# A change to a kernel

A Trainium2 kernel in raw Bass. Each change is traced through the code before it is run; then its result is given, and at the end why.

## The inputs

From the reference program:

~~~python
D_MODEL = 1024
BATCH = 1
SEQ = 1024
DEPTH = 2
N_HEADS_A = 8
HEAD_DIM_A = 64
ROT_DIM = HEAD_DIM_A // 4
ROPE_THETA = 500000.0
DILATED_BRANCHES = ((128, 1), (512, 4), (2048, 16))
N_HEADS_B = 4
DV_B = 128
DK_B = DV_B // 2
GATE_RANK = 16
GATE_TAU = 16.0
GLA_CHUNK = 64
D_SGU = D_MODEL
N_GROUPS_C = 8
GROUP_C = D_SGU // N_GROUPS_C
SGU_CHUNK = 128
D_FF = 2816
CONV_W = 3
A_WIDTH = N_HEADS_A * HEAD_DIM_A
B_QK = N_HEADS_B * DK_B
B_V = N_HEADS_B * DV_B
AB_SPLITS = (A_WIDTH, A_WIDTH, A_WIDTH, B_QK, B_QK, B_V, B_V, GATE_RANK)
W_IN_AB = 3 * A_WIDTH + 2 * B_QK + 2 * B_V + GATE_RANK
NEG = -1e30
EPS = 1e-6
kernel_name = 'hybrid_dilated_gla_sgu_convffn'
_drawn_inputs = setup_inputs
def setup_inputs(seed: int = 0) -> dict:
    key = jax.random.key(seed)
    ks = jax.random.split(key, 24)
    f32 = jnp.float32
    n_even = (DEPTH + 1) // 2
    n_odd = DEPTH // 2
    out_scale = (2 * DEPTH) ** -0.5
    def normal(k, shape, scale):
        return jax.random.normal(k, shape, f32) * scale
    def gain(k, shape):
        return 1.0 + 0.02 * jax.random.normal(k, shape, f32)
    x = normal(ks[0], (BATCH, SEQ, D_MODEL), 1.0)
    positions = (jnp.arange(SEQ, dtype=jnp.int32)[None, :]
                 + jax.random.randint(ks[1], (BATCH, 1), 0, 4096, dtype=jnp.int32))
    return {
        'x': x,
        'positions': positions,
        'norm_mix': gain(ks[2], (DEPTH, D_MODEL)),
        'norm_ffn': gain(ks[3], (DEPTH, D_MODEL)),
        'w_in_ab': normal(ks[4], (n_even, D_MODEL, W_IN_AB), D_MODEL ** -0.5),
        'w_gate_up': normal(ks[5], (n_even, GATE_RANK, B_QK), GATE_RANK ** -0.5),
        'b_gate_up': normal(ks[6], (n_even, B_QK), 0.1),
        'g_out_b': gain(ks[7], (n_even, DV_B)),
        'w_out_ab': normal(ks[8], (n_even, D_MODEL, D_MODEL), D_MODEL ** -0.5 * out_scale),
        'w_in_c': normal(ks[9], (n_odd, D_MODEL, 2 * D_SGU), D_MODEL ** -0.5),
        'g_sgu': gain(ks[10], (n_odd, D_SGU)),
        'w_spatial': normal(ks[11], (n_odd, N_GROUPS_C, SGU_CHUNK, SGU_CHUNK), SGU_CHUNK ** -0.5),
        'b_spatial': 1.0 + normal(ks[12], (n_odd, N_GROUPS_C, SGU_CHUNK), 0.05),
        'w_out_c': normal(ks[13], (n_odd, D_SGU, D_MODEL), D_SGU ** -0.5 * out_scale),
        'w_up': normal(ks[14], (DEPTH, D_MODEL, 2 * D_FF), D_MODEL ** -0.5),
        'conv_w': normal(ks[15], (DEPTH, CONV_W, 2 * D_FF), CONV_W ** -0.5),
        'conv_b': normal(ks[16], (DEPTH, 2 * D_FF), 0.01),
        'w_down': normal(ks[17], (DEPTH, D_FF, D_MODEL), D_FF ** -0.5 * out_scale),
        'norm_final': gain(ks[18], (D_MODEL,)),
    }
def setup_inputs(seed=0):
    import zlib
    import numpy as np
    out = dict(_drawn_inputs(seed))
    spreads = {}
    factors = {'norm_mix': 4.26,
     'norm_ffn': 5.096,
     'b_gate_up': 5.397,
     'g_out_b': 8.0,
     'g_sgu': 8.0,
     'b_spatial': 3.925,
     'conv_b': 8.0,
     'norm_final': 2.896}
    for name, (base, spread) in spreads.items():
        noise = np.random.default_rng([zlib.crc32(name.encode()), seed]).standard_normal(out[name].shape)
        drawn = base * np.exp(spread * noise) if base else spread * noise
        out[name] = jnp.asarray(drawn.astype(out[name].dtype))
    for name, factor in factors.items():
        out[name] = (out[name] * factor).astype(out[name].dtype)
    return out
~~~

## The kernel

This version passes the check below. Parts that the changes do not touch are left out, as marked.

~~~python
from collections import namedtuple
from contextlib import ExitStack
import numpy as np
import concourse.bass as bass
from concourse import mybir
F32 = mybir.dt.float32
F32R = mybir.dt.float32r
I32 = mybir.dt.int32
U32 = mybir.dt.uint32
ALU = mybir.AluOpType
ACT = mybir.ActivationFunctionType
P = 128
# ... lines 13 to 63 left out
def build(nc, xT, pos, consts, logmul, gains, wgu, bgu, wgl, w_in, w_out, w_u, w_v, w_outc, wsT, bsp,
          w_up, w_dn, conv, outT):
    with ExitStack() as ctx:
# ... lines 67 to 131 left out
        wgl_raw = sb("wgl_raw", 188, [P, KT, 16])
# ... lines 133 to 153 left out
        s_wglr = sem("w_gl_loaded")
# ... lines 155 to 287 left out
            return w_pair[pair_buffer(p)].rearrange("p t (j e c) -> p t e j c", e=2, c=P)
        def pair_loaded(F, p):
            return past(F.raw[pair_buffer(p)], 16 * (1 if p == 0 else (p - 1) // 2 + 2 if p % 2 else p // 2))
        def sums_of(p):
            return w_sum1 if p == 1 else w_sum
        def last_bank(h):
            return ps[:, 4 + h, 0:QUARTER if h else HALF]
        def use_tile(n):
            return d_early[n] if n < 4 else d_ring[(n - 4) % 8]
        def raw_loaded(F, kind, k):
            n = USES.index((kind, k))
            return past(F.draw[n % 8], raw_count(n + 1, n % 8))
        def summed(F, kind, k):
            return past(F.dsum, SUMS.index((kind, k)) + 1)
        def split_count(t):
            return t + 1 + min(max(t - D6 * NBLK + 1, 0), NBLK)
        def pair_at(t):
            i, s = t // NBLK, t % NBLK
            return NBLK - 1 - s if i == D3 else s
        def step_source(t):
            i, k = t // NBLK, pair_at(t)
            if i in (D2, D1, D4):
                return use_tile(USES.index(((2, 1, 0, 0, 4)[i], k)))
            return chain_b[:, k] if i == D7 else chain_a[:, k]
        def tile_done(h, k):
            return max(n for n, (_, m, _, half, _) in enumerate(ADDS) if half == h and m <= k < m + 2) + 1
        class Csem:
            def __init__(self):
                self.slot = sem("c_v_weight_slot_used")
                self.vf = sem("c_v_gelu")
                self.vsq = sem("c_v_squares")
                self.rn = sem("c_rstd_rows")
                self.rnf = sem("c_rstd_rows_taken")
                self.t = sem("c_tiny_steps")
                self.ta = sem("c_tiny_act")
                self.vn = sem("c_v_normed")
                self.ws = sem("c_spatial_masked")
                self.ready = sem("c_result_ready")
                self.free = sem("c_result_taken")
                self.u = sem("c_u_gelu")
                self.gated = sem("c_gated")
                self.used = sem("c_operand_used")
        C = Csem()
        class LastSem:
            def __init__(self, h):
                if h:
                    self.added = sem(f"last{h}_added")
                else:
                    self.weighted = sem("last0_weighted")
                self.sum = sem(f"last{h}_summed")
                self.step = sem(f"last{h}_vector_steps")
                self.guess = sem(f"last{h}_ln_exp")
                self.out = sem(f"last{h}_out")
        L = [LastSem(0), LastSem(1), LastSem(2)]
        class HalfNorm:
            def __init__(self):
                self.hi = sem("c_norm_hi")
                self.lo = sem("c_norm_lo")
        CN = HalfNorm()
        LAST = (slice(0, HALF), slice(HALF, S))
        QUARTER = HALF // 2
        GROUPS = (slice(0, HALF), slice(HALF, HALF + QUARTER), slice(HALF + QUARTER, S))
        s_rope_v = sem("rope_vector_steps")
        s_rope_a = sem("rope_scalar_steps")
        V_BANKS = (4, 5, 6, 0, 1, 2)
        WO_SLOT = (0, 1, 2, 3, 0, 1, 0, 1)
        SLOT = (3, 2, 0, 1)
        CU_SLOT = (3, 2)
        WOC_SLOT = (0, 1)
        R_A = 6 * NBP
        R_WO = R_A + 3 * NHP
        R_F0 = R_WO + KT
        R_V = R_F0
        R_CU = R_V + 2 * ST
        R_WOC = R_CU + KT
        R_F1 = R_WOC + KT
        block = ctx.enter_context(nc.Block())
        @block.sync
        def _(sp):
            def plain(n, src):
# ... lines 368 to 373 stand in the diff
                    plain(N_B, w_in[KB])
            sp.dma_start(cst[:], consts).then_inc(s_tab, 16)
            sp.dma_start(cw[:], conv).then_inc(s_tab, 16)
            sp.dma_start(pos_i[:], pos.partition_broadcast(P)).then_inc(s_tab, 16)
            sp.dma_start(lmul[:], logmul).then_inc(s_tab, 16)
            sp.wait_ge(s_setup, 2)
            sp.dma_start(wgu_sb[0:16, :], wgu).then_inc(s_tab, 16)
            sp.dma_start(wgu_sb[32:48, :], wgu).then_inc(s_tab, 16)
            sp.dma_start(wgu_sb[48:49, :], bgu).then_inc(s_tab, 16)
            for bp in range(NBP):
                for t, blk in enumerate((KB + bp, QB + bp, VB + 2 * bp, VB + 2 * bp + 1, RB + 2 * bp, RB + 2 * bp + 1)):
                    if bp + t:
                        plain(N_B + 6 * bp + t, w_in[blk])
            for hp in range(NHP):
                for t, blk in enumerate((VA + hp, KA + hp, QA + hp)):
                    plain(N_A + 3 * hp + t, w_in[blk])
            for m in range(KT):
                plain(N_WO + m, w_out[m])
            def ffn(F, layer, base, prev):
                def pair(p, s_free, count):
                    sp.wait_ge(s_free, count)
                    sp.dma_start(w_pair[pair_buffer(p)][:], w_up[layer, 2 * p:2 * p + 2].rearrange("t p n -> p t n")
                                 ).then_inc(F.raw[pair_buffer(p)].sem, 16)
                def keep(p):
                    sp.wait_ge(*past(F.gated, p + 1))
                    sp.dma_start(g_dram[layer][p], gst[:, p % 2, :]).then_inc(F.kept[p % 2].sem, 16)
                def load_w(dst, block, k, done):
                    m, e = block
                    sp.dma_start(dst[:, 0, :], w_dn[layer, 2 * k + e, :, m * HALF:(m + 1) * HALF]).then_inc(done.sem, 16)
                def load_g(dst, block, k, done):
                    e, h = block
                    sp.wait_ge(*past(F.kept[e], 16 * (k + 1)))
                    sp.dma_start(dst[:, 1, :], g_dram[layer][2 * k + e, :, h * HALF:(h + 1) * HALF]).then_inc(done.sem, 16)
                def use(n):
                    kind, k = USES[n]
                    if kind == 5:
                        load_w(chain_a[:, k], A21, k, F.dfa[k])
                        load_g(chain_a[:, k], G11, k, F.dfa[k])
                    if kind == 7:
                        if k >= 4:
                            sp.wait_ge(*summed(F, 7, k - 4))
                        load_w(chain_b[:, k], A11, k, F.dfb[k % 4])
                        load_g(chain_b[:, k], G22, k, F.dfb[k % 4])
                    if n >= 12:
                        was, j = USES[n - 8]
                        if was in (2, 1, 4):
                            sp.wait_ge(*past(F.dlo, split_count({2: D2, 1: D1, 4: D4}[was] * NBLK + j)))
                        else:
                            sp.wait_ge(*summed(F, was, j))
                    w, g = RAW[kind]
                    load_w(use_tile(n), w, k, F.draw[n % 8])
                    if g is not None:
                        load_g(use_tile(n), g, k, F.draw[n % 8])
                def last_g(k):
                    sp.wait_ge(*summed(F, 4, k))
                    load_g(chain_a[:, k], G22, k, F.dfa[k])
                pair(0, s_wsplit, base)
                for m in range(KT):
                    sp.wait_ge(prev.added, m + 1)
                    sp.dma_start(x_dram[layer][m], x[:, m, :]).then_inc(s_x[m], 16)
                    if m == KT - 2:
                        pair(1, *past(F.wlo, 2))
                pair(2, *past(F.wlo, lows(1, GC)))
                for p in range(FT - 2):
                    if p + 3 < FT:
                        pair(p + 3, *past(F.wlo, lows(p + 1, GD)))
                    keep(p)
                sp.wait_ge(*past(F.wlo, lows(FT - 1, GD)))
                sp.wait_ge(*past(F.prod, products(FT - 1, P1)))
                for n in range(4):
                    use(n)
                keep(FT - 2)
                sp.wait_ge(*past(F.prod, products(FT - 1, P4)))
                for n in range(4, 8):
                    use(n)
                keep(FT - 1)
                for n in range(8, len(USES)):
                    use(n)
                    kind, k = USES[n - 8]
                    if kind == 4:
                        last_g(k)
                    if n == 14:
                        for i in range(2):
                            sp.wait_ge(*past(F.kept[i], 16 * (FT // 2)))
                    if 14 <= n < 18 or 40 <= n < 44:
                        m = n - 14 if n < 18 else n - 36
                        sp.dma_start(x[:, m, :], x_dram[layer][m]).then_inc(s_x[m], 16)
            ffn(f0, 0, N_F0, WO)
            for t in range(8):
                if t < 2:
                    sp.wait_ge(*past(f0.dlo, split_count(D3 * NBLK + 1)))
                plain(N_V + t, w_v[t])
                if t == 3:
                    sp.wait_ge(*past(f0.dk, STEPS))
                    sp.dma_start(bspb[:], bsp.partition_broadcast(P)).then_inc(s_cmx, 16)
                    sp.dma_start(wst[:], wsT).then_inc(s_cmx, 16)
# ... lines 470 to 474 left out
            for h, cols in enumerate(GROUPS):
                for i, k in enumerate(HALF_TILES[min(h, 1)]):
                    if h < 2 or i % 2 == 0:
                        sp.wait_ge(L[h].out, i + 1)
                        sp.dma_start(outT[k][:, cols], x[:, k, cols]).then_inc(s_out, 16)
            sp.wait_ge(s_out, 16 * 3 * KT)
        @block.gpsimd
        def _(pool):
# ... lines 483 to 496 left out
            pool.wait_ge(s_wglr, 16)
            pool.memset(wgl_both[:, :, 16:32].bitcast(F32), 0.0).then_inc(s_wgl, 1)
            pool.tensor_scalar(wgl_both[:, :, 0:16], wgl_raw[:], 1.0, None, ALU.mult).then_inc(s_whi, 1)
            pool.wait_ge(s_whi, 1)
            pool.tensor_tensor(wgl_both[:, :, 32:48], wgl_raw[:], wgl_both[:, :, 0:16].bitcast(F32), ALU.subtract
# ... lines 502 to 1693 left out
            for m in range(2, KT - 1):
                c_scale(8 + m, m)
                c_gate(m)
            for k in range(KT - 1):
                split_low(WOC, k, k)
            c_scale(8 + KT - 1, KT - 1)
            c_gate(KT - 1)
            split_low(WOC, KT - 1, KT - 1)
            residual(WOC, R_WOC, norms[3], f1, 1)
            ffn(f1, 1, norms[3], norms[4], True)
            def last_add(q, m):
                cols = GROUPS[1 + q]
                dve.wait_ge(*past(f1.dres, 4 * q + m + 1))
                dve.wait_ge(*past(f1.xadd, 9 + m // 2))
                dve.tensor_tensor(x[:, m, cols], x[:, m, cols], ps[:, m, q * QUARTER:(q + 1) * QUARTER], ALU.add
                                  ).then_inc(L[1 + q].added, 1)
            def last_accumulate(q, m):
                cols = GROUPS[1 + q]
                dve.wait_ge(*past(f1.hsq[1], 4 + 4 * q + m + 1))
                dve.wait_ge(*past(f1.hacc[1], 3 + 3 * q + m if m else 3))
                dve.tensor_tensor(acc[:, cols], acc[:, cols], sq[:, m % 2, cols], ALU.add).then_inc(f1.hacc[1].sem, 1)
            def last_refine(h):
                v, t, y = sq[:, 0, GROUPS[h]], sq[:, 1, GROUPS[h]], rstd[:, GROUPS[h]]
                dve.wait_ge(L[h].guess, 1)
                dve.scalar_tensor_tensor(t, last_bank(h), D * EPS, y, ALU.add, ALU.mult).then_inc(L[h].step, 1)
                dve.wait_ge(L[h].step, 1)
                dve.scalar_tensor_tensor(v, t, -0.5 / D, y, ALU.mult, ALU.mult).then_inc(L[h].step, 1)
                dve.wait_ge(L[h].step, 2)
                dve.scalar_tensor_tensor(y, v, 1.5, y, ALU.add, ALU.mult).then_inc(L[h].step, 1)
                dve.wait_ge(L[h].step, 3)
            def last_scale(h, items):
                cols = GROUPS[h]
                for i in items:
                    k = HALF_TILES[min(h, 1)][i]
                    if h == 0:
                        dve.wait_ge(L[0].weighted, i + 1)
                        dve.tensor_tensor(x[:, k, cols], x[:, k, cols], rstd[:, cols], ALU.mult).then_inc(L[h].out, 1)
                    else:
                        dve.scalar_tensor_tensor(x[:, k, cols], x[:, k, cols], gain[:, G_FIN + k:G_FIN + k + 1],
                                                 rstd[:, cols], ALU.mult, ALU.mult).then_inc(L[h].out, 1)
            for i in range(4):
                half_accumulate(f1, 1, i)
            last_add(0, 0)
            last_accumulate(0, 0)
            last_refine(0)
            last_add(0, 1)
            last_add(0, 2)
            last_accumulate(0, 1)
            last_scale(0, range(1))
            last_accumulate(0, 2)
            last_add(0, 3)
            last_scale(0, range(1, 3))
            last_add(1, 0)
            last_scale(0, range(3, 4))
            last_accumulate(1, 0)
            last_add(1, 1)
            last_scale(0, range(4, 5))
            last_accumulate(1, 1)
            last_scale(0, range(5, 6))
            last_add(1, 2)
            last_refine(1)
            last_accumulate(1, 2)
            last_add(1, 3)
            last_scale(0, range(6, KT))
            last_scale(1, range(2))
            last_refine(2)
            last_scale(1, range(2, KT))
            last_scale(2, range(KT))
        @block.scalar
        def _(act):
            def guess(norm):
                act.wait_ge(*past(norm.var, 1))
                act.activation(rstd[:], sq[:, 0, :], ACT.Ln).then_inc(norm.ln.sem, 1)
                act.wait_ge(*past(norm.ln, 1))
                act.activation(rstd[:], rstd[:], ACT.Exp, scale=-0.5).then_inc(norm.exp.sem, 1)
            def high(norm, k):
                act.activation(act_hi[:, k, :], x[:, k, :], ACT.Copy, scale=gain[:, norm.col + k:norm.col + k + 1]
                               ).then_inc(norm.hi.sem, 1)
            def square(norm, k):
                if k >= 3:
# ... lines 1774 to 1780 stand in the diff
                act.wait_ge(s_x[k], 16)
                high(norms[0], k)
            for k in range(KT):
                square(norms[0], k)
            guess(norms[0])
            def b_gate_exps(bp):
                act.wait_ge(*b_taken(b_index("g", bp)))
                act.activation(b_e[:], b_e[:], ACT.Exp).then_inc(B.e, 1)
                act.wait_ge(B.e, 6 * bp + 1)
                act.activation(b_e[:], b_e[:], ACT.Ln, bias=1.0).then_inc(B.e, 1)
            def b_exps(bp):
                act.wait_ge(B.dec, 6 * bp + 1)
                act.activation(b_e[:], b_e[:], ACT.Exp).then_inc(B.e, 1)
                act.wait_ge(B.dec, 6 * bp + 3)
                act.activation(b_v[:], b_e[:], ACT.Exp).then_inc(B.e, 1)
                act.wait_ge(B.e, 6 * bp + 4)
                act.activation(b_e[:], b_e[:], ACT.Exp, scale=-1.0).then_inc(B.e, 1)
                act.activation(b_cum[:], b_cum[:], ACT.Exp).then_inc(B.e, 1)
            def b_silu(bp, h):
                act.wait_ge(*b_taken(b_index("r", bp, h)))
                r = oT[:, 4 + 2 * bp + h, :]
                act.activation(r, r, ACT.Silu).then_inc(B.silu, 1)
            def b_square(bp, h):
                act.wait_ge(*b_taken(b_index("o", bp, h)))
                act.activation((b_v if h == 0 else b_att)[:], (b_k if h == 0 else b_q)[bp][:], ACT.Square
                               ).then_inc(B.osq[h], 1)
            def b_guess(bp, h):
                act.wait_ge(*b_taken(b_index("ss", bp, h)))
                y = out_guess(bp, h)
                act.activation(y, out_variance(h), ACT.Ln).then_inc(B.oe[h], 1)
            def b_root(bp, h):
                y = out_guess(bp, h)
                act.wait_ge(B.oe[h], 2 * bp + 1)
                act.activation(y, y, ACT.Exp, scale=-0.5).then_inc(B.oe[h], 1)
            b_gate_exps(0)
            b_exps(0)
            b_silu(0, 0)
            b_silu(0, 1)
            b_square(0, 0)
            b_square(0, 1)
            act.wait_ge(s_rope_v, 10)
            act.activation(ropeS[:], r_a[:], ACT.Sin).then_inc(s_rope_a, 1)
            act.activation(r_r[:], r_a[:], ACT.Sin, scale=0.5).then_inc(s_rope_a, 1)
            act.wait_ge(s_rope_a, 2)
            act.activation(ropeC[:], r_r[:], ACT.Square).then_inc(s_rope_a, 1)
            act.wait_ge(s_rope_a, 3)
            act.activation(ropeC[:], ropeC[:], ACT.Identity, scale=-2.0, bias=1.0).then_inc(s_rope_a, 1)
            b_gate_exps(1)
            b_guess(0, 0)
            b_guess(0, 1)
            b_root(0, 0)
            b_root(0, 1)
            b_exps(1)
            b_silu(1, 0)
            b_silu(1, 1)
            def take_vn(hp, h):
                act.wait_ge(A.vt, 2 * hp + h + 1)
                if hp >= 2:
                    act.wait_ge(A.pv, 16 * (hp - 1))
                act.activation(a_vn[hp % 2][:, 4 * h:4 * h + 4, :].rearrange("p a b -> p (a b)"), ps[:, h, :], ACT.Copy
                               ).then_inc(A.vn, 1)
            def exp(U):
                keys = (unit(U)[1] + 1) * P
                act.wait_ge(A.max, U + 1)
                if U >= 4:
                    act.wait_ge(A.rl, U - 3)
                act.activation(a_s[:, U % 3, 0:keys], a_s[:, U % 3, 0:keys], ACT.Exp, scale=-1.0,
                               bias=tiny[:, 8 + U % 4:9 + U % 4], accum_out=tiny[:, 12 + U % 4:13 + U % 4]
                               ).then_inc(A.e, 1)
            def take(U, gi):
                n = min(4, unit(U)[1] + 1 - 4 * gi)
                act.wait_ge(A.pt, groups_before(U) + gi + 1)
                if U >= 2:
                    act.wait_ge(A.pv, U - 1)
                act.activation(a_pt[:, U % 2, 4 * gi * P:(4 * gi + n) * P], ps[:, 6, 0:n * P], ACT.Copy).then_inc(A.ptf, 1)
            def split_high(O, k):
                src = oT[:, k, :] if O is WO else vs[:, k, :, :].rearrange("p a b -> p (a b)")
                act.activation(act_hi[:, k, :], src, ACT.Copy).then_inc(O.hi, 1)
            take_vn(0, 0)
            take_vn(0, 1)
# ... lines 1861 to 2114 left out
def kernel(x, positions, norm_mix, norm_ffn, w_in_ab, w_gate_up, b_gate_up, g_out_b, w_out_ab, w_in_c, g_sgu,
# ... lines 2116 to 2133 left out
    arrays = {
# ... lines 2135 to 2141 left out
        "wgl": w_in_ab[:, 3072:].reshape(KT, P, 16).transpose(1, 0, 2).reshape(P, KT * 16),
# ... lines 2143 to 2161 left out
~~~

## The check

Each version is built for the chip and then run in the instruction-level simulator with its race detector on. The run must end, and the outputs must be finite and agree with the reference within bounds. A version can fail by a data race, a semaphore race, a deadlock, NaN or inf, wrong values, a read of memory that it has not written, or a refusal by the build. The simulator fills memory that was never written with NaN and refuses most reads of bytes that still belong to an earlier tile. The race detector takes semaphore waits and drains, with what follows from them, as order. Queue order serves between TensorE's matmuls and transposes, except in the row-tile case below; on another engine it does not order a compute instruction's write after an earlier compute instruction's read, whatever the distance. It also counts as data races, when nothing orders them, two engines on one PSUM bank and 32-partition quadrant, reads included; two matmuls from different row tiles of one tiling mode into one bank and quadrant; and two Pool instructions in which different Q7 cores both read or both write the same 16 partitions, the cores being counted from each operand's start partition. A wait on an engine's compute instruction covers its earlier compute instructions. Most reads of SBUF or PSUM bytes last written under another tensor's name are refused, padding included.

## Change 1, to the kernel above

~~~diff
--- before.py
+++ after.py
@@ -368,6 +368,7 @@
                 if n >= 2:
                     sp.wait_ge(s_wsplit, n - 1)
                 sp.dma_start(w_raw[:, n % 2, :], src).then_inc(s_wdma[n % 2], 16)
+            sp.dma_start(wgl_raw[:], wgl.rearrange("p (k n) -> p k n", n=16)).then_inc(s_wglr, 16)
             for k in range(KT):
                 sp.dma_start(x[:, k, :], xT[k]).then_inc(s_x[k], 16)
                 if k == 0:
@@ -1774,7 +1775,6 @@
                     act.wait_ge(*past(norm.acc, k - 2))
                 act.activation(sq[:, k % 2, :] if k else acc[:], x[:, k, :], ACT.Square).then_inc(norm.sq.sem, 1)
             act.dma_start(gain[:], gains).then_inc(s_cst, 16)
-            act.dma_start(wgl_raw[:], wgl.rearrange("p (k n) -> p k n", n=16)).then_inc(s_wglr, 16)
             act.wait_ge(s_cst, 16)
             act.activation(tiny[:, 60:61], gain[:, 0:1], ACT.Copy).then_inc(s_preload, 1)
             for k in range(KT):
~~~

### Trace

1. The hunks, in order.
 - Hunk 1, sync queue: adds `sp.dma_start(wgl_raw[:], wgl.rearrange("p (k n) -> p k n", n=16)).then_inc(s_wglr, 16)` after the definition of `plain` and before the `x` loop. It touches `wgl_raw` (`[P, KT, 16]`), DRAM `wgl`, and semaphore `s_wglr`.
 - Hunk 2, scalar queue: removes the same `dma_start` between the `gain` load and `act.wait_ge(s_cst, 16)`. Same buffer, same semaphore.

2. Scope of the added line. It stands at the indentation of `for k in range(KT):`, hence in the body of `_(sp)` and not inside `plain`. `plain` is called many times; had the line been in it, `s_wglr` would rise repeatedly. In the diff the line follows the `sp.dma_start(w_raw[...])` line but is indented by 12 spaces against 16, so it runs once. `s_wglr` ends at 16 as before.

3. Operands. The host array is `w_in_ab[:, 3072:].reshape(KT, P, 16).transpose(1, 0, 2).reshape(P, KT * 16)`, shape [128, 128] with KT = 1024/128 = 8. The rearrange gives [128, 8, 16], equal to `wgl_raw`. Is the sync queue a legal issuer? The Trainium skill's DMA page gives plain loads to SP or ACT alike, both HWDGE; casts and accumulates need GpSimd. The same expression on ACT involved no cast unless SP differs, and both are the same kind of queue. The outermost dim is 128 on both sides, so k = 16 engines, with 8 rows of 16 elements per partition: few descriptors, far below 65,535. Closed.

4. Name resolution. `wgl_raw`, `wgl` and `s_wglr` are defined in `build` before `nc.Block()`: `wgl_raw = sb("wgl_raw", 188, [P, KT, 16])` and `s_wglr = sem("w_gl_loaded")`. `wgl` is a parameter. No local of the sync function shadows them in the printed part. Closed.

5. Can the reader run early? Pool does `pool.wait_ge(s_wglr, 16)` before `pool.tensor_scalar(wgl_both[:, :, 0:16], wgl_raw[:], ...)` and before the subtraction. Only the full 16 passes, and the moved DMA is the sole printed increment of `s_wglr`. With one DMA on this semaphore no partial sums from another transfer can fill the count. Order from DMA to Pool is kept.

6. The address of `wgl_raw`. The second argument, 188, looks like a placement, so the buffer may share bytes with another tensor. Does the earlier issue overwrite something still live, or get overwritten? Before the change the load was the second instruction of the printed ACT body after function definitions, with no wait ahead of it: `act.dma_start(gain...)` carries none. After the change it is the first in sync, also with no wait. In both versions it may land at any time from kernel start. Any writer of the same bytes had to be ordered after the Pool reads in the earlier version too. Anything ordered through ACT's own program order is the remaining question.

7. Did an ACT instruction rely on the load by transitivity? A later wait on an ACT compute instruction does not by itself cover a DMA that ACT issued: the queue only issues it. So nothing could take `wgl_raw` as landed from an ACT compute instruction merely because it stands behind the load in ACT's program order. A later user of address 188 is ordered through the Pool reads, whose completion implies that the DMA landed; that chain does not name the issuing queue. The left-out lines 13 to 131 hold the `sb` placement, so the overlap cannot be listed, but the start condition is the same.

8. The lines left on ACT. `act.wait_ge(s_cst, 16)` now follows the `gain` load directly. `s_cst` reaches 16 from that load, so `act.activation(tiny[:, 60:61], gain[:, 0:1], ACT.Copy)` still reads landed bytes. The `s_x[k]` waits are unchanged.

9. The sync queue behind the added line. The DMA waits on nothing, so it cannot block `x[:, 0, :]` or `plain(N_B, w_in[KB])`. For k = 0 the call issues `w_raw` with its own `s_wdma`; k = 1 to 7 issue only `x`. Each has its own destination and semaphore. Later waits such as `sp.wait_ge(s_setup, 2)` do not count `s_wglr`. Could the `s_setup` work depend on `s_wglr`, closing a cycle? The load now precedes that wait on sync, so `s_wglr` rises regardless. No cycle.

10. Does completion order on sync matter? The skill says completion is not FIFO per issuing engine; each sync load here has a named semaphore of its own, and `s_x`, `s_wdma` and `s_tab` counts are untouched by the new one. That closes it.

11. Weighing: no value, count or wait changes; only the issuing queue and the time of issue do. The riskiest access is the write of `wgl_raw` at kernel start, closed by `pool.wait_ge(s_wglr, 16)` on the reader side and by the equally wait-free start in the earlier version. The residual is the unseen placement at 188. The forecast is a pass.

Verdict before the run: it passes the check (chance of passing: 96 in 100).

### Result

The version passed the check. It also gave the right result on a Trainium2 chip.

## Why change 1 passed

A near version deadlocked:

~~~text
DeadlockException: Deadlock detected!
simulate(): machine quiescent with 30 timeline(s) still parked — deadlock:
  core 0 I-1325: parked on SemWait { wait: SyncWait { sync_type: semaphore, id: 102, ant_name: Some("w_gl_loaded"), wait_mode: sem_ge_imm, wait_value: Some(16), wait_reg: None }, receive_overhead_ns: 35 }
  core 0 I-13814: parked on SemWait { wait: SyncWait { sync_type: semaphore, id: 124, ant_name: Some("norm_sum"), wait_mode: sem_ge_imm, wait_value: Some(1), wait_reg: None }, receive_overhead_ns: 7 }
[cut]
~~~

From that version to this one:

~~~diff
--- before.py
+++ after.py
@@ -369,4 +369,5 @@
                     sp.wait_ge(s_wsplit, n - 1)
                 sp.dma_start(w_raw[:, n % 2, :], src).then_inc(s_wdma[n % 2], 16)
+            sp.dma_start(wgl_raw[:], wgl.rearrange("p (k n) -> p k n", n=16)).then_inc(s_wglr, 16)
             for k in range(KT):
                 sp.dma_start(x[:, k, :], xT[k]).then_inc(s_x[k], 16)
~~~

The change moves the only printed increment of `s_wglr` from the scalar queue to the sync queue. Pool stops at `pool.wait_ge(s_wglr, 16)` before it reads `wgl_raw` into `wgl_both`, so exactly one load must still raise that semaphore. The added `sp.dma_start(wgl_raw[:], ...).then_inc(s_wglr, 16)` stands outside `plain`, before the `x` loop and behind no printed wait. It is therefore issued once at the start and brings the semaphore to 16.

The DMA page of the Trainium skill allows plain loads from SP or ACT. It also says the full 16 means that all data has landed, so Pool's wait orders the read on either queue.

The near version differs by that one line: the load is gone from the scalar queue and absent from sync. Nothing printed then raises `w_gl_loaded`, and I-1325 is parked on `w_gl_loaded` with value 16, which fits Pool's wait. I-13814, parked on `norm_sum`, is likely a later consequence; its chain is not printed. The deciding rule comes from the code, and the message confirms it: a wait needs an increment that reaches its value.

The trace in hindsight. The forecast was right. Step 5 decided it, with steps 2 and 9: one load, one full increment, no wait ahead of it, and Pool waiting on it.

Step 10 is false in "each sync load here has a named semaphore of its own": seven loads (`cst`, `cw`, `pos_i`, `lmul`, two of `wgu`, one of `bgu`) share `s_tab`. The new load does have `s_wglr` to itself among the printed lines, so the conclusion holds.

Step 6 rested on the left-out placement at 188. The passing run settles that doubt for the simulator, and the right result was also obtained on the chip. The near version's message supports step 5's claim that no other increment fills `s_wglr`.

To carry over. When a DMA load is moved from one issuing queue to another, check that exactly one issue with its increment remains, that no wait ahead of it depends on its reader, and that the reader waits on the full 16.
